# Hybrid block: gated linear attention, SB attention, squared-ReLU MLP

A Trainium2 kernel in Tile, and a series of changes to it. Each change is traced through the code, then its result is given.

The kernel normalises and transposes `x`, projects it, runs a gated linear attention by chunk (`gla_core`) and a second attention by head pair (`sb_step`), mixes both through sigmoid gates, and ends with a squared-ReLU MLP. Most float32 matmul operands are split into a `hi` and a `lo` part, and `mm3` adds three matmuls into one PSUM bank; the MLP products are combined by sums and differences so that seven replace eight. PE does matmuls and transposes, ScalarE and VectorE evacuate PSUM and split, GpSimd takes some elementwise work, and DMAs move weights and DRAM intermediates. Buffers are tagged slots in pools: `x0` to `x3` of `xlow`, the `raw`, `whi` and `wlo` rings, and eight PSUM banks in the last phases (`mm` 4, `tr` 2, `fill` 2). Tracked reads and writes and slot releases keep the data in order, since a tile takes its slot at its first write and frees it after its last user.

## The inputs

The reference program's inputs, by name, type and shape:

~~~text
x: float32 [1, 1024, 1024]
norm_mix: float32 [1, 1024]
w_in: float32 [1, 1024, 6672]
w_gate_up: float32 [1, 16, 512]
b_gate_up: float32 [1, 512]
gla_norm: float32 [1, 256]
w_proj_sb: float32 [1, 512, 1024]
w_proj_gla: float32 [1, 1024, 1024]
w_out: float32 [1, 1024, 1024]
norm_mlp: float32 [1, 1024]
w_ff1: float32 [1, 1024, 4096]
w_ff2: float32 [1, 4096, 1024]
norm_final: float32 [1024]
~~~

## The kernel

This version passes the check below. Parts that the changes do not touch are left out, as marked.

~~~python
from contextlib import ExitStack
import concourse.bass as bass
import concourse.tile as tile
from concourse import mybir
from concourse.masks import make_identity
from concourse._compat import with_exitstack
F32 = mybir.dt.float32
F32R = mybir.dt.float32r
I32 = mybir.dt.int32
AF = mybir.ActivationFunctionType
ALU = mybir.AluOpType
PSUM = bass.MemoryType.PSUM
DRAM = bass.MemoryType.DRAM
P = 128
T = 1024
D = 1024
NT = T // P
KT = D // P
HALF = 512
FF = 4096
NF = FF // P
EPS = 1e-6
SB_PAIRS = 4
SB_D = 64
G_HEADS = 4
DV = 256
RANK = 16
TAU = 16.0
LEVELS = (64, 32, 16, 8, 4, 2)
GLA_FILL = (1, 1, 0, 1, 1, 0, 1, 3)
VG_AHEAD = 1
VG_START = 2
MASK_AFTER = 4
WG_AFTER = 2
SB_GATES = (3, 2, 3)
SB_FILL = ((0, 1, 3, 2, 1, 2, 0, 1), (0, 1, 3, 1, 1, 1, 1, 1), (0, 1, 2, 2, 1, 2, 1, 1), (0, 2, 2, 2, 3, 1, 1, 1))
SBQ, SBK, SBV = 0, 512, 1024
GQ, GK, GV, GO, GL = 1536, 2048, 2560, 3584, 4608
GATE_A, GATE_B = 4624, 5648
@with_exitstack
def hybrid_block_kernel(ctx, tc, x, norm_mix, w_in, w_gate_up, b_gate_up, gla_norm, w_proj_sb, w_proj_gla,
# ... lines 42 to 46 left out
    const = ctx.enter_context(tc.tile_pool(name="const", bufs=1))
    wp = ctx.enter_context(tc.tile_pool(name="wp", bufs=2))
    dram = ctx.enter_context(tc.tile_pool(name="dram", bufs=1, space=DRAM))
    small = ctx.enter_context(tc.tile_pool(name="small", bufs=4))
    nc.scalar.preload_act_table_set("natural_log_exp_and_others")
    ident = const.tile([P, P], F32, name="ident")
    make_identity(nc, ident)
    mhalf = const.tile([P, 1], F32, name="mhalf")
    nc.vector.memset(mhalf, -0.5)
    one = const.tile([P, 1], F32, name="one")
    nc.vector.memset(one, 1.0)
    mix_b = dram.tile([KT, P, T], F32, name="mix_b")
    gate_a = dram.tile([KT, P, T], F32, name="gate_a")
    gate_b = dram.tile([KT, P, T], F32, name="gate_b")
    o_gla = dram.tile([KT, P, T], F32, name="o_gla")
    x2_d = [dram.tile([P, D], F32, name=f"x2_d{tt}") for tt in range(NT)]
    def split_sb(hi, lo, src, hi_eng, lo_eng=nc.vector):
        if hi_eng is nc.scalar:
            nc.scalar.copy(out=hi, in_=src)
        else:
            hi_eng.tensor_copy(out=hi, in_=src)
        lo_eng.tensor_tensor(out=lo, in0=src, in1=hi.bitcast(F32), op=ALU.subtract)
    def load_w(shape, pieces, pool=None, tag="w", lo_eng=nc.vector, bufs=2):
        pool = pool or wp
        raw = wp.tile(shape, F32, tag="raw", name="raw", bufs=2)
        for dst, src in pieces(raw):
            nc.sync.dma_start(out=dst, in_=src)
        hi = pool.tile(shape, F32R, tag=tag + "hi", name="whi", bufs=bufs)
        lo = pool.tile(shape, F32R, tag=tag + "lo", name="wlo", bufs=bufs)
        split_sb(hi, lo, raw, nc.scalar, lo_eng)
        return hi, lo
    def load_cols(w, c0, nk=KT):
        return load_w([P, nk, P], lambda r: [(r, w[:, c0:c0 + P].rearrange("(k p) c -> p k c", p=P))])
    def load_nat(w, c0, pool=None, tag="w", lo_eng=nc.vector):
        return [load_w([P, 4, DV], lambda r: [(r, w[kh * 512:(kh + 1) * 512, c0:c0 + DV].rearrange("(k p) c -> p k c", p=P))],
                       pool=pool, tag=tag, lo_eng=lo_eng)
                for kh in range(2)]
    rstd_ins = []
    def rstd_of(ss, n):
        ms = small.tile([P, 1], F32, tag="ms", name="ms")
        if n == 1:
            nc.vector.tensor_scalar(out=ms, in0=ss, scalar1=EPS, scalar2=None, op0=ALU.add)
        else:
            nc.vector.scalar_tensor_tensor(out=ms, in0=ss[:, 0:1], scalar=EPS, in1=ss[:, 1:2], op0=ALU.add, op1=ALU.add)
        r = small.tile([P, 1], F32, tag="rstd", name="rstd")
        rstd_ins.append(nc.gpsimd.tensor_tensor(out=r, in0=ms, in1=mhalf, op=ALU.pow).ins)
        return r
    def square_sum(out, in_, ss, n):
        return nc.scalar.activation(out=out, in_=in_, func=AF.Square, scale=float(n) ** -0.5, accum_out=ss).ins
    def mm3(ps, sh, sl, mh, ml, first, last):
        nc.tensor.matmul(ps, lhsT=sh, rhs=mh, start=first, stop=False)
        nc.tensor.matmul(ps, lhsT=sh, rhs=ml, start=False, stop=False)
        nc.tensor.matmul(ps, lhsT=sl, rhs=mh, start=False, stop=last)
    big = ctx.enter_context(tc.tile_pool(name="big", bufs=1))
    def big_tiles(shape, name):
        return [tuple(big.tile(shape, F32R, tag=f"big_{t}{i}", name=f"{name}_{t}{i}") for t in ("hi", "lo")) for i in range(2)]
    ht = big_tiles([P, KT, HALF], "ht")
    ps_fill = ctx.enter_context(tc.tile_pool(name="ps_fill", bufs=2, space=PSUM))
    ps_stack = ExitStack()
    ps = ps_stack.enter_context(tc.tile_pool(name="ps", bufs=1, space=PSUM))
    def bank(shape, tag, bufs=1, name="bank"):
        return ps.tile(shape, F32, tag=tag, name=name, bufs=bufs)
    def transpose_hl(src, dst, tags, bufs=1):
        for kg in range(2):
            pt = (ps_fill if tags[kg] == "fill" else ps).tile([P, 4, P], F32, tag=tags[kg], name="pt", bufs=bufs)
            for j in range(4):
                nc.tensor.transpose(pt[:, j, :], src[kg][:, j * P:(j + 1) * P], ident)
            hi, lo = dst(kg)
            nc.scalar.copy(out=hi, in_=pt)
            nc.vector.tensor_tensor(out=lo, in0=pt, in1=hi.bitcast(F32), op=ALU.subtract)
    def proj_t(w, half):
        whi, wlo = w
        acc = ps_fill.tile([P, HALF], F32, tag="fill", name="mmt")
        hh, hl = ht[half]
        for k in range(KT):
            mm3(acc, whi[:, k, :], wlo[:, k, :], hh[:, k, :], hl[:, k, :], k == 0, k == KT - 1)
        return acc
    def proj_n(w, tt, n, ring="mm"):
        if ring == "fill":
            acc = ps_fill.tile([P, n], F32, tag="fill", name="mmn")
        else:
            acc = bank([P, n], "mm", 2, "mmn")
        sl = slice(tt % 4 * P, (tt % 4 + 1) * P)
        hh, hl = ht[tt // 4]
        per = KT // len(w)
        for k in range(KT):
            whi, wlo = w[k // per]
            mm3(acc, hh[:, k, sl], hl[:, k, sl], whi[:, k % per, :], wlo[:, k % per, :], k == 0, k == KT - 1)
        return acc
    stage = ctx.enter_context(tc.tile_pool(name="stage", bufs=2))
    fillers = []
    def fill(n=1):
        for _ in range(min(n, len(fillers))):
            fillers.pop(0)()
    def queue_unit(load, halves):
        w = []
        def half_unit(i):
            if not w:
                w.append(load())
            halves(w[0], i)
        for i in range(2):
            fillers.append(lambda i=i: half_unit(i))
    def queue_gate(c0, dst):
        def halves(w, half):
            acc = proj_t(w, half)
            raw = stage.tile([P, HALF], F32, tag="gate", name="gate", bufs=2)
            nc.scalar.copy(out=raw, in_=acc)
            nc.sync.dma_start(out=dst[:, half * HALF:(half + 1) * HALF], in_=raw)
        queue_unit(lambda: load_cols(w_in, c0), halves)
    gates = [(GATE_B + ct * P, gate_b[ct]) for ct in range(KT)] + [(GATE_A + ct * P, gate_a[ct]) for ct in range(KT)]
    gla_stack = ExitStack()
    gc = gla_stack.enter_context(tc.tile_pool(name="gc", bufs=1))
    gw = gla_stack.enter_context(tc.tile_pool(name="gw", bufs=1))
    NLEV = 7
    glow = gc.tile([96, T], F32R, name="glow")
    nc.gpsimd.memset(glow.bitcast(F32), 0.0)
    g_mix = []
    x_tiles = []
    norm_ins = dict(act=[], dve=[])
    def load_x(tt):
        halves = []
        for j in range(2):
            xt = gw.tile([P, HALF], F32, tag="lev", name="xt", bufs=NLEV)
            nc.sync.dma_start(out=xt, in_=x[tt * P:(tt + 1) * P, j * HALF:(j + 1) * HALF])
            halves.append(xt)
        x_tiles.append(halves)
    def norm_in(tt):
        halves = x_tiles[tt]
        ss = small.tile([P, 2], F32, tag="ss2", name="ss2")
        for j in range(2):
            junk = gw.tile([P, HALF], F32, tag="tmp", name="junk", bufs=2)
            ins = square_sum(junk, halves[j], ss[:, j:j + 1], D)
        norm_ins["act"].append(ins)
        r = rstd_of(ss, 2)
        for j in range(2):
            ins = nc.vector.scalar_tensor_tensor(out=halves[j], in0=halves[j], scalar=r, in1=g_mix[j], op0=ALU.mult, op1=ALU.mult)
        norm_ins["dve"].append(ins.ins)
        sl = slice(tt % 4 * P, (tt % 4 + 1) * P)
        hh, hl = ht[tt // 4]
        transpose_hl(halves, lambda kg: (hh[:, kg * 4:kg * 4 + 4, sl], hl[:, kg * 4:kg * 4 + 4, sl]),
                     (("sc", "tr"), ("st", "o"))[tt % 2])
    def load_vo(h, j, lo_eng=nc.vector):
        def pieces(r):
            rows = slice(2 * j * P, 2 * (j + 1) * P)
            return [(r[:, :, i * DV:(i + 1) * DV], w_in[rows, c0 + h * DV:c0 + (h + 1) * DV].rearrange("(k p) c -> p k c", p=P))
                    for i, c0 in enumerate((GV, GO))]
        return load_w([P, 2, 2 * DV], pieces, pool=gw, tag="wvo", lo_eng=lo_eng, bufs=4)
    load_x(0)
    for j in range(2):
        g = gw.tile([P, HALF], F32, tag="cs", name="g_mix", bufs=2)
# ... lines 197 to 208 left out
    with tc.issue_after(norm_ins["act"][WG_AFTER]):
        bias_g = gc.tile([P, G_HEADS], F32, name="bias_g")
        nc.scalar.dma_start(out=bias_g, in_=b_gate_up[0].rearrange("(h p) -> p h", p=P))
        gain = gc.tile([P, 2], F32, name="gain")
        nc.scalar.dma_start(out=gain, in_=gla_norm[0].rearrange("(j p) -> p j", p=P))
        wg_raw = gw.tile([96, 512], F32, tag="lev", name="wg_raw", bufs=NLEV)
# ... lines 215 to 217 left out
    with tc.issue_after(norm_ins["dve"][WG_AFTER]):
        wg = gc.tile([96, 512], F32R, name="wg")
# ... lines 220 to 222 left out
    with tc.issue_after(rstd_ins[MASK_AFTER]):
        for H in (32, 16, 8, 4, 2, 1):
            nb = 64 // H
            mf = gw.tile([P, nb, H], F32, tag="on", name="mf", bufs=2)
# ... lines 227 to 231 left out
            mi = gc.tile([P, nb, H], I32, name=f"mask{H}")
            nc.vector.tensor_copy(out=mi, in_=mf)
            masks[H] = mi
        ones = gc.tile([P, P], F32R, name="ones")
        nc.gpsimd.memset(ones.bitcast(F32), 1.0)
    keep = gc.tile([P, 4, P], F32, name="keep")
    nc.gpsimd.memset(keep, 1.0)
    nc.gpsimd.memset(keep[:, :, 0:1], 0.0)
    wl_raw = gw.tile([P, KT, RANK], F32, tag="on", name="wl_raw", bufs=2)
    nc.scalar.dma_start(out=wl_raw, in_=w_in[:, GL:GL + RANK].rearrange("(k p) c -> p k c", p=P))
    wl = gw.tile([P, KT, 48], F32R, tag="lev", name="wl", bufs=NLEV)
    nc.gpsimd.memset(wl.bitcast(F32), 0.0)
    split_sb(wl[:, :, 0:RANK], wl[:, :, 32:48], wl_raw, nc.vector)
    def queue_gla_qk(h):
        res = [[None, None], [None, None]]
        def q_half(w, half):
            q1 = gw.tile([P, 4, 192], F32, tag="q1", name="q1", bufs=2)
            acc = proj_t(w, half)
            nc.scalar.mul(out=q1[:, :, 64:192], in_=acc.rearrange("p (c t) -> p c t", t=P), mul=float(P) ** -0.5)
            res[half][0] = q1
        def k_half(w, half):
            kT = gw.tile([P, 4, P], F32, tag="kT", name="kT", bufs=2)
            acc = proj_t(w, half)
            nc.scalar.copy(out=flat(kT), in_=acc)
            res[half][1] = kT
# ... lines 257 to 261 left out
    def flat(ap):
        return ap.rearrange("p c t -> p (c t)")
    def gla_pre(h, half, q1, kT):
        qv = q1[:, :, 64:192]
        cs = gw.tile([P, 4, P], F32, tag="cs", name="cs", bufs=2)
# ... lines 267 to 269 left out
        ab = gw.tile([P, HALF], F32, tag="tmp", name="ab", bufs=2)
# ... lines 271 to 273 left out
        la = gw.tile([P, HALF], F32, tag="la", name="la", bufs=1)
# ... lines 275 to 277 left out
        def fac(out, in_):
            nc.scalar.activation(out=out, in_=in_, func=AF.Exp, scale=1.0 / TAU)
# ... lines 280 to 284 left out
        e0 = gw.tile([P, 4, P], F32, tag="tmp", name="e0", bufs=2)
        fac(e0, cs)
        dec = gw.tile([P, 4], F32, tag="dec", name="dec", bufs=2)
        nc.vector.tensor_copy(out=dec, in_=e0[:, :, P - 1])
        nc.vector.tensor_tensor(out=e0, in0=e0, in1=qv, op=ALU.mult)
        qh_hi = gw.tile([P, 4, P], F32R, tag="qhh", name="qh_hi", bufs=1)
        qh_lo = gw.tile([P, 4, P], F32R, tag="qhl", name="qh_lo", bufs=1)
        split_sb(qh_hi, qh_lo, e0, nc.scalar)
        kh = gw.tile([P, 4, P], F32, tag="tmp", name="kh", bufs=2)
# ... lines 294 to 296 left out
        kt_hi = gw.tile([P, 4, P], F32R, tag="kth", name="kt_hi", bufs=1)
        kt_lo = gw.tile([P, 4, P], F32R, tag="ktl", name="kt_lo", bufs=1)
# ... lines 299 to 304 left out
        for H in LEVELS:
            L = gw.tile([P, 4, P], F32, tag="lev", name=f"lev{H}", bufs=NLEV)
            def blk(ap):
                return ap.rearrange("p c (b two i) -> p c b two i", two=2, i=H)
            def side(ap, r):
                return blk(ap)[:, :, :, r, :]
            def merged(ap, r):
                return flat(ap).rearrange("p (b two i) -> p b two i", two=2, i=H)[:, :, r, :]
# ... lines 313 to 320 left out
        near_hi = gw.tile([P, 4, 192], F32R, tag="nrh", name="near_hi", bufs=1)
        near_lo = gw.tile([P, 4, 192], F32R, tag="nrl", name="near_lo", bufs=1)
# ... lines 323 to 325 left out
    def gla_vg(c, w):
        both = proj_n(w, c, 2 * DV)
        acc, psg = both[:, 0:DV], both[:, DV:2 * DV]
        v_hi = gw.tile([P, DV], F32R, tag="vhi", name="v_hi", bufs=3)
        v_lo = gw.tile([P, DV], F32R, tag="vlo", name="v_lo", bufs=3)
        nc.scalar.copy(out=v_hi, in_=acc)
        nc.vector.tensor_tensor(out=v_lo, in0=acc, in1=v_hi.bitcast(F32), op=ALU.subtract)
        sg = gw.tile([P, DV], F32, tag="silu", name="sg", bufs=3)
# ... lines 334 to 340 left out
    def gla_core(h, c, pre, vg):
        v_hi, v_lo, sg = vg
        lev, dec = pre["lev"], pre["dec"]
        (qh_hi, qh_lo), (kt_hi, kt_lo) = pre["qh"], pre["kt"]
        j = c % 4
        sc = bank([P, HALF], "sc", 1, "sc")
        for i, H in enumerate(LEVELS[1:]):
            right = lev[H][:, j, :].rearrange("p (b two i) -> p b two i", two=2, i=H)[:, :, 1, :]
            nc.tensor.matmul(sc[:P - H, i * 64:(i + 1) * 64], lhsT=lev[H][:, j, :P - H], rhs=right, start=True, stop=True)
        nc.tensor.matmul(sc[:, 320:512], lhsT=ones, rhs=pre["near"][0][:, j, :], start=True, stop=False)
        nc.tensor.matmul(sc[:, 320:512], lhsT=ones, rhs=pre["near"][1][:, j, :], start=False, stop=True)
        pst = bank([P, HALF], "st", 1, "pst")
        p64, pk = pst[0:64, 256:320], pst[:, 0:DV]
        nc.tensor.matmul(pst[:, 256:320], lhsT=lev[64][:, j, :], rhs=lev[64][:, j, 64:128], start=True, stop=True)
        sT = gw.tile([P, P], F32, tag="sT", name="sT", bufs=2)
        nc.vector.tensor_tensor(out=sT, in0=sc[:, 384:512], in1=ident, op=ALU.mult)
        nc.scalar.copy(out=sT[0:64, 64:128], in_=p64)
        for i, H in enumerate((32, 16, 8, 4, 2, 1)):
            dst = sT.rearrange("p (b two i) -> p b two i", two=2, i=H)[:, :, 1, :]
            src = sc[:, i * 64:(i + 1) * 64].rearrange("p (b i) -> p b i", i=H)
            nc.vector.copy_predicated(out=dst[:P - H], mask=masks[H][:P - H], data=src[:P - H])
        s_hi = gw.tile([P, P], F32R, tag="shi", name="s_hi", bufs=2)
        s_lo = gw.tile([P, P], F32R, tag="slo", name="s_lo", bufs=2)
        split_sb(s_hi, s_lo, sT, nc.scalar)
        state = carry.get("state")
        po = bank([P, DV], "o", 1, "po")
        if c > 0:
            mm3(po, qh_hi[:, j, :], qh_lo[:, j, :], state[1], state[2], True, False)
        mm3(po, s_hi, s_lo, v_hi, v_lo, c == 0, True)
        if c < NT - 1:
            mm3(pk, kt_hi[:, j, :], kt_lo[:, j, :], v_hi, v_lo, True, True)
            sn = gw.tile([P, DV], F32, tag="state", name="sn", bufs=2)
            if c == 0:
                nc.scalar.copy(out=sn, in_=pk)
            else:
                nc.vector.scalar_tensor_tensor(out=sn, in0=state[0], scalar=dec[:, j:j + 1], in1=pk,
                                               op0=ALU.mult, op1=ALU.add)
            n_hi = gw.tile([P, DV], F32R, tag="sthi", name="n_hi", bufs=2)
            n_lo = gw.tile([P, DV], F32R, tag="stlo", name="n_lo", bufs=2)
            split_sb(n_hi, n_lo, sn, nc.scalar)
            carry["state"] = (sn, n_hi, n_lo)
        on = gw.tile([P, DV], F32, tag="on", name="on", bufs=2)
        ss = small.tile([P, 1], F32, tag="ss", name="ss")
# ... lines 384 to 391 left out
        if c % 2 == 1:
            ot = gw.tile([P, 2, 256], F32, tag="ot", name="ot", bufs=2)
# ... lines 394 to 401 left out
    for half in range(2):
# ... lines 403 to 407 left out
        gl = gw.tile([P, HALF], F32, tag="la", name="gl", bufs=1)
# ... lines 409 to 443 left out
    xlow = ctx.enter_context(tc.tile_pool(name="xlow", bufs=1))
    o_sb = [xlow.tile([P, T], F32, tag=f"x{p}", name=f"o_sb{p}") for p in range(SB_PAIRS)]
    sb_stack = ExitStack()
    sp = sb_stack.enter_context(tc.tile_pool(name="sp", bufs=1))
    ps = sb_stack.enter_context(tc.tile_pool(name="ps_sb", bufs=1, space=PSUM))
    rows = (slice(0, 64), slice(64, 128))
    def queue_sb_values(g, res):
        w = []
        def value(tt):
            if not w:
                w.append(load_nat(w_in, SBV + g * DV))
            acc = proj_n(w[0], tt, DV, "fill")
            v2 = sp.tile([P, 4, 2, SB_D], F32R, tag="v2", name="v2", bufs=10)
            src = acc.rearrange("p (h d) -> p h d", d=SB_D)
            nc.scalar.copy(out=v2[:, :, 0, :], in_=src)
            nc.vector.tensor_tensor(out=v2[:, :, 1, :], in0=src, in1=v2[:, :, 0, :].bitcast(F32), op=ALU.subtract)
            res.insert(0, v2)
        return [lambda tt=tt: (value(tt + 1), value(tt)) for tt in range(NT - 2, -1, -2)]
    def queue_sb_qk(p):
        qs, ks, kl = [], [], []
        def q_half(w, half):
            if not qs:
                qs.extend(sp.tile([P, T], F32R, tag=f"qs{e}", name="qs", bufs=2) for e in range(2))
            sl = slice(half * HALF, (half + 1) * HALF)
            acc = proj_t(w, half)
            for e in range(2):
                me, other = rows[e], rows[1 - e]
                nc.scalar.copy(out=qs[e][me, sl], in_=acc[me, :])
                nc.vector.tensor_tensor(out=qs[e][other, sl], in0=acc[me, :], in1=qs[e][me, sl].bitcast(F32),
                                        op=ALU.subtract)
        def k_half(w, half):
            if not ks:
                ks.extend(sp.tile([P, T], F32R, tag=f"ks{e}", name="ks", bufs=2) for e in range(2))
                kl.extend(sp.tile([P, T], F32R, tag=f"kl{e}", name="kl", bufs=2) for e in range(2))
# ... lines 478 to 490 left out
    def sb_step(p, tp, e, qk, vs):
# ... lines 492 to 495 left out
        for i in range(2):
# ... lines 497 to 499 left out
            beta = sp.tile([P, width], F32, tag=f"beta{i}", name="beta", bufs=2)
            fail = sp.tile([P, width], F32, tag=f"fail{i}", name="fail", bufs=1)
# ... lines 502 to 519 left out
        for j0 in range(0, nblk, 2):
            pt = bank([P, 2, 2, P], "tr", 2, "ptw")
            w_hi = sp.tile([P, 2, 2, P], F32R, tag="w_hi", name="w_hi", bufs=2)
            w_lo = sp.tile([P, 2, 2, P], F32R, tag="w_lo", name="w_lo", bufs=2)
# ... lines 524 to 545 left out
    def sb_core(p, qk, vs, n_must):
        steps = [(tp, e) for tp in reversed(range(NT // 2)) for e in range(2)]
        given = 0
        for (tp, e), n in zip(steps, SB_FILL[p]):
            sb_step(p, tp, e, qk, vs)
            fill(n)
            given += n
        fill(n_must - given)
# ... lines 554 to 575 left out
    def load_b(half):
        bt.append(tuple(big.tile([P, KT, HALF], F32R, tag=f"big_{t}{half}", name=f"bt_{t}{half}") for t in ("hi", "lo")))
        for k in range(0, KT, 2):
            raw = wp.tile([P, 2, HALF], F32, tag="raw", name="raw", bufs=2)
            nc.sync.dma_start(out=raw, in_=o_gla[k:k + 2, :, half * HALF:(half + 1) * HALF].rearrange("k p t -> p k t"))
            split_sb(bt[half][0][:, k:k + 2, :], bt[half][1][:, k:k + 2, :], raw, nc.scalar)
    def queue_b(ct):
        def halves(w, half):
# ... lines 584 to 586 left out
            sg = stage.tile([P, HALF], F32, tag="gate", name="sg", bufs=2)
            nc.sync.dma_start(out=sg, in_=gate_b[ct][:, sl])
            nc.scalar.activation(out=sg, in_=sg, func=AF.Sigmoid)
            acc = ps_fill.tile([P, HALF], F32, tag="fill", name="pb")
# ... lines 591 to 597 left out
    for ct in range(KT):
        queue_b(ct)
    for i in range(0, len(fillers), 4):
        fillers[i:i + 4] = [fillers[i + j] for j in (0, 2, 1, 3)]
    fillers[:0] = late
    sb_core(SB_PAIRS - 1, qk, vals[1], 0)
    sb_stack.close()
    ps = ctx.enter_context(tc.tile_pool(name="ps2", bufs=1, space=PSUM))
    wo_stack = ExitStack()
    wo_pool = wo_stack.enter_context(tc.tile_pool(name="wo_pool", bufs=1, side="right"))
    wo = []
    def load_wo(pool, k):
        raw = wp.tile([P, D], F32, tag="raw", name="raw", bufs=2)
        load = nc.sync.dma_start(out=raw, in_=w_out[k * P:(k + 1) * P, :]).ins
        hi, lo = (pool.tile([P, D], F32R, name=f"wo_{t}{k}") for t in ("hi", "lo"))
        split_sb(hi, lo, raw, nc.scalar)
        wo.append((hi, lo))
        return load
    mixt = big_tiles([P, 4, KT, P], "mixt")
    with tc.tile_pool(name="ap", bufs=1) as ap:
        oa_hi = ap.tile([P, SB_PAIRS, T], F32R, name="oa_hi")
        oa_lo = ap.tile([P, SB_PAIRS, T], F32R, name="oa_lo")
        for k in range(SB_PAIRS):
            for half in range(2):
                sl = slice(half * HALF, (half + 1) * HALF)
                split_sb(oa_hi[:, k, sl], oa_lo[:, k, sl], o_sb[k][:, sl], nc.scalar)
        fill(len(fillers))
        for ct in range(KT):
            if 1 < ct < 6:
                load_wo(wo_pool, ct - 2)
            whi, wlo = load_cols(w_proj_sb, ct * P, nk=4)
            for half in range(2):
                sl = slice(half * HALF, (half + 1) * HALF)
                ma = ap.tile([P, HALF], F32, tag="ma", name="ma", bufs=3)
                mb = ap.tile([P, HALF], F32, tag="mb", name="mb", bufs=3)
                nc.sync.dma_start(out=ma, in_=gate_a[ct][:, sl])
                nc.scalar.activation(out=ma, in_=ma, func=AF.Sigmoid)
                nc.sync.dma_start(out=mb, in_=mix_b[ct][:, sl])
                acc = bank([P, HALF], "mm", 4, "pa")
                for k in range(SB_PAIRS):
                    mm3(acc, whi[:, k, :], wlo[:, k, :], oa_hi[:, k, sl], oa_lo[:, k, sl], k == 0, k == SB_PAIRS - 1)
                nc.vector.tensor_tensor(out=ma, in0=acc, in1=ma, op=ALU.mult)
                nc.vector.tensor_tensor(out=ma, in0=ma, in1=mb, op=ALU.add)
                hi, lo = (m[:, :, ct, :] for m in mixt[half])
                m3 = ma.rearrange("p (a t) -> p a t", t=P)
                split_sb(hi, lo, m3, nc.scalar)
    x2 = []
    col_halves = (slice(0, HALF), slice(HALF, D))
    c_lo, c_hi = col_halves
    def load_x2(tt):
        x2.append(xlow.tile([P, D], F32, tag=f"x{tt % 4}", name=f"x2_{tt}"))
        return nc.sync.dma_start(out=x2[tt], in_=x[tt * P:(tt + 1) * P, :])
    def load_g(src):
        g = []
        for sl in col_halves:
            g.append(stage.tile([P, HALF], F32, tag="gate", name="g_row", bufs=2))
            nc.sync.dma_start(out=g[-1], in_=src[sl].partition_broadcast(P))
        return g
    def add(out, in0, in1, eng=nc.vector):
        eng.tensor_tensor(out=out, in0=in0, in1=in1, op=ALU.add)
    def sub(out, in0, in1, eng=nc.vector):
        eng.tensor_tensor(out=out, in0=in0, in1=in1, op=ALU.subtract)
    def bank4(n, name):
        pool = ps_fill if n % 2 else ps
        return pool.tile([P, HALF], F32, tag="fill" if n % 2 else "tr", name=name, bufs=2)
    fp = ctx.enter_context(tc.tile_pool(name="fp", bufs=1))
    hp_stack = ExitStack()
    hp = hp_stack.enter_context(tc.tile_pool(name="hp", bufs=1))
    def fp_half(tag, bufs=2):
        return fp.tile([P, HALF], F32, tag=tag, name=tag, bufs=bufs)
    def norm_tiles(tt):
        if tt >= 6:
            return [x2[tt][:, sl] for sl in col_halves]
        if tt in (2, 3):
            return [fp_half("a21"), fp_half("s1")]
        hn = hp.tile([P, D], F32, tag="hn", name="hn", bufs=4)
        return [hn[:, sl] for sl in col_halves]
    wo_pool = wo_stack.enter_context(tc.tile_pool(name="wo_pool2", bufs=1, side="right"))
    for k in range(4, KT):
        last_load = load_wo(wo_pool, k)
    with tc.issue_after(last_load):
        for tt in range(4):
            load_x2(tt)
        g_mlp = load_g(norm_mlp[0])
    hns = []
    parts = []
    for t2 in range(NT // 2):
        accs = []
        todo = [(tt, ch) for tt in (2 * t2, 2 * t2 + 1) for ch in range(2)]
        for tt, ch in todo:
            accs.append(bank([P, HALF], "mm", 4, "pw"))
        order = [(k, i) for k in range(KT) for i in range(4)] if t2 == 0 else [(k, i) for i in range(4) for k in range(KT)]
        for k, i in order:
            tt, ch = todo[i]
            mh, ml = mixt[tt // 4]
            sl = col_halves[ch]
            mm3(accs[i], mh[:, tt % 4, k, :], ml[:, tt % 4, k, :], wo[k][0][:, sl], wo[k][1][:, sl], k == 0, k == KT - 1)
        for tt in (2 * t2, 2 * t2 + 1):
            sums = small.tile([P, 2], F32, tag="ss2", name="sums")
            for ch, sl in enumerate(col_halves):
                add(x2[tt][:, sl], accs[(tt % 2) * 2 + ch], x2[tt][:, sl])
                square_sum(accs[(tt % 2) * 2 + ch], x2[tt][:, sl], sums[:, ch:ch + 1], D)
            hn = norm_tiles(tt)
            nc.sync.dma_start(out=x2_d[tt], in_=x2[tt])
            r = rstd_of(sums, 2)
            for ch, sl in enumerate(col_halves):
                nc.vector.scalar_tensor_tensor(out=hn[ch], in0=x2[tt][:, sl], scalar=r, in1=g_mlp[ch],
                                               op0=ALU.mult, op1=ALU.mult)
            hns.append(hn)
            if tt < 4:
                load_x2(tt + 4)
        if t2 == 1:
            ha, hb = (big.tile([P, 4, KT, P], F32R, tag=f"big_{t}0", name=f"h2t_{t}") for t in ("hi", "lo"))
            for tt in range(4):
                transpose_hl(hns[tt],
                             lambda kg: (ha[:, tt, kg * 4:kg * 4 + 4, :], hb[:, tt, kg * 4:kg * 4 + 4, :]), ("tr", "fill"), 2)
        for tt in range(2 * t2, 2 * t2 + 2):
            if tt < 4:
                continue
            h0, h1 = hns[tt - 4], hns[tt]
            st = hp.tile([P, HALF], F32, tag="st", name="st", bufs=2) if tt < 6 else fp_half("s2")
            sub(h0[0], h0[0], h1[0])
            sub(st, h1[1], h0[0])
            add(h1[0], h1[0], h1[1], nc.vector if tt < 6 else nc.gpsimd)
            sub(h0[1], h0[1], st)
            parts.append((st, h0[0], h1[0], h1[1], h0[1]))
    wo_stack.close()
    sop_stack = ExitStack()
    sop = sop_stack.enter_context(tc.tile_pool(name="sop", bufs=1, side="right"))
    sbig = [big.tile([P, 2, 4, 4, P], F32R, tag=f"big_{t}1", name=f"s_{t}") for t in ("hi", "lo")]
    s_ops = [tuple(b[:, i] for b in sbig) for i in range(2)]
    s_ops += [tuple(sop.tile([P, 4, 4, P], F32R, name=f"s_{t}{i}") for t in ("hi", "lo")) for i in range(2, 5)]
    n_tr = 0
    def transpose_parts(js):
        nonlocal n_tr
        for j in js:
            for o in range(5):
                pt = bank4(n_tr, "pt").rearrange("p (k c) -> p k c", c=P)
                n_tr += 1
                for k in range(4):
                    nc.tensor.transpose(pt[:, k, :], parts[j][o][:, k * P:(k + 1) * P], ident)
                hi, lo = (t[:, j] for t in s_ops[o])
                nc.scalar.copy(out=hi, in_=pt)
                sub(lo, pt, hi.bitcast(F32))
    def op_k(o):
        if o == "A11":
            return lambda k: (ha[:, :, k, :], hb[:, :, k, :])
        if o == "A12":
            return lambda k: (ha[:, :, 4 + k, :], hb[:, :, 4 + k, :])
        return lambda k: tuple(t[:, :, k, :] for t in s_ops[("S2", "S3", "S1", "A22", "S4").index(o)])
    n_pr = 0
    def product(w, o):
        nonlocal n_pr, n_tr
        if n_pr % 2:
            acc = bank4(n_tr, "pq")
            n_tr += 1
        else:
            acc = bank([P, HALF], "mm", 4, "pq")
        n_pr += 1
        mv = op_k(o)
        for k in range(4):
            mh, ml = mv(k)
            mm3(acc, w[0][:, k, :], w[1][:, k, :], mh, ml, k == 0, k == 3)
        return acc
    pools2 = [wp]
    n_st = [0, 0]
    def ring(shape, dtype, kind):
        i = kind == "raw"
        pool = pools2[n_st[i] % len(pools2)]
        if kind != "whi":
            n_st[i] += 1
        return pool.tile(shape, dtype, tag=kind, name=kind, bufs=2)
    def pair(srcs):
        whi = ring([P, 2, 4, P], F32R, "whi")
        wlo = ring([P, 2, 4, P], F32R, "wlo")
        if srcs[0].shape[1] == 2:
            split_sb(whi, wlo, srcs[0], nc.scalar)
        else:
            for i, src in enumerate(srcs):
                split_sb(whi[:, i], wlo[:, i], src, nc.scalar)
        return [(whi[:, i], wlo[:, i]) for i in range(2)]
    aops = {o: dram.tile([NF // 2, P, HALF], F32, name=f"aop_{o}") for o in ("A11", "A12", "A22", "S1", "S2", "S3", "S4")}
    n_low = 0
    def low_tile(shape, name):
        nonlocal n_low
        n_low += 1
        return xlow.tile(shape, F32, tag=f"x{(n_low - 1) % 4}", name=name)
    def ff1_first(g, w):
        c = low_tile([P, 2, HALF], "c11")
        nc.scalar.copy(out=c[:, 1], in_=product(w[0], "A11"))
        add(c[:, 0], product(w[1], "A12"), c[:, 1])
        return c
    lead = []
    def ff1_lead(g):
        raw = wp.tile([P, 2, 4, P], F32, tag="raw", name="raw", bufs=2)
        nc.sync.dma_start(out=raw, in_=w_ff1[:, g * 2 * P:(g * 2 + 1) * P].rearrange("(h k p) c -> p h k c", p=P, h=2))
        lead.append(ff1_first(g, pair((raw,))))
    def temp(tag, shape=(P, HALF)):
        return sop.tile(list(shape), F32, tag=tag, name=tag)
    def ff1_prep(g):
        raw = []
        for kh in range(2):
            raw.append(ring([P, 4, 2 * P], F32, "raw"))
            nc.sync.dma_start(out=raw[kh], in_=w_ff1[kh * HALF:(kh + 1) * HALF, g * 2 * P:(g + 1) * 2 * P]
                              .rearrange("(k p) c -> p k c", p=P))
        b11, b12 = raw[0][:, :, :P], raw[0][:, :, P:]
        b21, b22 = raw[1][:, :, :P], raw[1][:, :, P:]
        w1 = pair((b11, b21)) if g >= LEAD else None
        ta = temp("ta", (P, 2, 4, P))
        sub(ta[:, 1], b12, b11, nc.gpsimd)
        sub(ta[:, 0], b22, ta[:, 1], nc.gpsimd)
        wt = pair((ta,))
        tb = temp("tb", (P, 2, 4, P))
        sub(tb[:, 0], b22, b12, nc.gpsimd)
        sub(tb[:, 1], b21, ta[:, 0], nc.gpsimd)
        return w1, wt, tb, b22
    def ff1(g, w1, wt, tb, b22):
        def relu_sq(c):
            nc.vector.scalar_tensor_tensor(out=c, in0=c, scalar=0.0, in1=c, op0=ALU.max, op1=ALU.mult)
        def store(o, c):
            nc.sync.dma_start(out=aops[o][g], in_=c)
        c = lead[g] if g < LEAD else ff1_first(g, w1)
        a11, u2 = c[:, 0], c[:, 1]
        relu_sq(a11)
        store("A11", a11)
        add(u2, product(wt[0], "S2"), u2)
        pc = product(wt[1], "S1")
        p5 = temp("p5")
        nc.scalar.copy(out=p5, in_=pc)
        add(p5, p5, u2, nc.gpsimd)
        t3_, t4_ = pair((tb,))
        u3 = temp("u3")
        add(u3, product(t3_, "S3"), u2)
        d = low_tile([P, 2, HALF], "c2")
        a12, a22 = d[:, 0], d[:, 1]
        add(a22, pc, u3)
        relu_sq(a22)
        store("A22", a22)
        w22 = pair((b22,))[0]
        a21 = fp_half("a21")
        add(a21, product(t4_, "A22"), u3)
        relu_sq(a21)
        s1 = fp_half("s1")
        add(s1, a21, a22, nc.gpsimd)
        store("S1", s1)
        sub(a21, a11, a21, nc.gpsimd)
        store("S3", a21)
        s2 = fp_half("s2")
        sub(s2, s1, a11, nc.gpsimd)
        store("S2", s2)
        add(a12, product(w22, "S4"), p5)
        relu_sq(a12)
        store("A12", a12)
        s4 = fp_half("s4", 1)
        sub(s4, a12, s2, nc.gpsimd)
        store("S4", s4)
    LEAD = 3
    ff1_lead(0)
    transpose_parts((0, 1))
    hp_stack.close()
    pools2.append(ctx.enter_context(tc.tile_pool(name="s2", bufs=1)))
    n_st = [1, 1]
    ready = ff1_prep(0)
    ff1_lead(1)
    transpose_parts((2,))
    ff1_lead(2)
    transpose_parts((3,))
    for g in range(NF // 2):
        ff1(g, *(ready if g == 0 else ff1_prep(g)))
    sop_stack.close()
    r3_stack = ctx.enter_context(tc.tile_pool(name="r3", bufs=1, side="right"))
    xf = ctx.enter_context(tc.tile_pool(name="xf", bufs=1))
    def resident(name, pool, tags):
        return [pool.tile([P, 8, HALF], F32, tag=t, name=f"{name}{i}") for i, t in enumerate(tags)]
    def load_b(out, kk, dd, k):
        f = 2 * k + kk
        nc.sync.dma_start(out=out, in_=w_ff2[f * P:(f + 1) * P, col_halves[dd]])
    NK = NF // 2
    TAIL = 3
    n_ring = 0
    def product2(n, o, b_of, tail=False):
        nonlocal n_ring
        accs = [bank([P, HALF], "mm", 4, "pp") if n % 2 == 0 else bank4(i, "pp") for i in range(4)]
        held = []
        for k in range(NK):
            pool = pools2[n_ring % 2]
            n_ring += 1
            raw = pool.tile([P, 2, HALF], F32, tag="raw", name="raw", bufs=2)
# ... lines 886 to 888 left out
            hi = pool.tile([P, 2, HALF], F32R, tag="whi", name="whi", bufs=2)
            lo = pool.tile([P, 2, HALF], F32R, tag="wlo", name="wlo", bufs=2)
# ... lines 891 to 906 left out
    def streamed(kk, dd):
        return lambda k, raw: load_b(raw, kk, dd, k)
# ... lines 909 to 911 left out
    def at(r, k):
        return r[k // 8][:, k % 8]
    def b11(k, raw):
        load_b(at(r1, k), 0, 0, k)
        return at(r1, k)
    def t1(k, raw):
        load_b(at(r2, k), 0, 1, k)
        sub(at(r1, k), at(r2, k), at(r1, k))
        return at(r1, k)
    def t2(k, raw):
        load_b(at(r3, k), 1, 1, k)
        sub(at(r1, k), at(r3, k), at(r1, k))
        return at(r1, k)
    def t3(k, raw):
        sub(at(r2, k), at(r3, k), at(r2, k))
        return at(r2, k)
    def t4(k, raw):
        load_b(raw, 1, 0, k)
        sub(at(r1, k), raw, at(r1, k))
        return at(r1, k)
    u = [fp_half(t) for t in ("a21", "s1") for _ in range(2)]
    v = xf.tile([P, 4, HALF], F32, name="v")
    xh = xf.tile([P, 4, D], F32, name="x3_0")
    x3 = [xh[:, i] for i in range(4)]
    def load_x3(tt):
        nc.sync.dma_start(out=x3[tt], in_=x2_d[tt])
    def b11x(k, raw):
        if k % 4 == 3:
            load_x3(k // 4)
        return b11(k, raw)
    def t3x(k, raw):
        if k % 4 == 0:
            tt = 4 + k // 4
            x3.append(low_tile([P, D], f"x3_{tt}"))
            load_x3(tt)
        return t3(k, raw)
# ... lines 948 to 970 left out
    def finish(tt, acc, ch):
        xt = x3[tt]
        tsl = slice(tt * P, (tt + 1) * P)
        sums = small.tile([P, 2], F32, tag="ss2", name="sums")
# ... lines 975 to 991 left out
_INS = ['x', 'norm_mix', 'w_in', 'w_gate_up', 'b_gate_up', 'gla_norm', 'w_proj_sb', 'w_proj_gla', 'w_out',
        'norm_mlp', 'w_ff1', 'w_ff2', 'norm_final']
_OUTS = [((1, 1024, 1024), 'float32')]
def kernel(**inputs):
# ... lines 996 to 1002 left out
    for name in _INS:
        a = _np.ascontiguousarray(inputs[name])
        arrays[f"in_{name}_dram"] = a
        args.append(nc.dram_tensor(f"in_{name}_dram", a.shape, _mybir.dt.from_np(a.dtype), kind="ExternalInput").ap())
    for i, (shape, dtype) in enumerate(_OUTS):
        dt = _mybir.dt.from_np(_np.dtype(dtype))
        args.append(nc.dram_tensor(f"out_{i}_dram", shape, dt, kind="ExternalOutput").ap())
# ... lines 1010 to 1014 left out
~~~

## The check

Each version is built for the chip and then run in the instruction-level simulator with its race detector on. The run must end, and the outputs must be finite and agree with the reference within bounds. A version can fail by a data race (a PSUM bank conflict among them), a semaphore race, a deadlock, NaN or inf, wrong values, a read of memory that it has not written, or a refusal by the build. The simulator fills memory that was never written with NaN and refuses most reads of bytes that still belong to an earlier tile. Tile gives a tile its slot at its first write; tiles of one tag take their slots in the order in which the code first writes them, while other ready work may be reordered; a deadlock over slots is found when the kernel is built.

## Change 1, to the kernel above

~~~diff
--- before.py
+++ after.py
@@ -694,11 +694,14 @@
             mm3(accs[i], mh[:, tt % 4, k, :], ml[:, tt % 4, k, :], wo[k][0][:, sl], wo[k][1][:, sl], k == 0, k == KT - 1)
         for tt in (2 * t2, 2 * t2 + 1):
             sums = small.tile([P, 2], F32, tag="ss2", name="sums")
+            hn = norm_tiles(tt)
             for ch, sl in enumerate(col_halves):
-                add(x2[tt][:, sl], accs[(tt % 2) * 2 + ch], x2[tt][:, sl])
-                square_sum(accs[(tt % 2) * 2 + ch], x2[tt][:, sl], sums[:, ch:ch + 1], D)
-            hn = norm_tiles(tt)
-            nc.sync.dma_start(out=x2_d[tt], in_=x2[tt])
+                acc = accs[(tt % 2) * 2 + ch]
+                add(x2[tt][:, sl], acc, x2[tt][:, sl])
+                last_square = square_sum(hn[ch], x2[tt][:, sl], sums[:, ch:ch + 1], D)
+            last_store = nc.sync.dma_start(out=x2_d[tt], in_=x2[tt]).ins
+            if tt == 4:
+                hold = (last_square, last_store)
             r = rstd_of(sums, 2)
             for ch, sl in enumerate(col_halves):
                 nc.vector.scalar_tensor_tensor(out=hn[ch], in0=x2[tt][:, sl], scalar=r, in1=g_mlp[ch],
~~~

The change calls `norm_tiles` before the residual add, writes the elementwise output of `square_sum` to `hn[ch]` instead of the PSUM accumulator, and records `hold`. Two things are to be checked: whether for every `tt` the buffer behind `hn[ch]` may be overwritten before `x2[tt]` is stored and normalised, and whether the `hn`, `a21` and `s1` slots are free at their earlier first write.

`norm_tiles` gives `hp` tiles for tt 0, 1, 4 and 5, and `a21` with `s1` for tt 2 and 3. For tt 6 and 7 it returns `[x2[tt][:, sl] for sl in col_halves]`, so there `hn[ch]` is the same memory as `x2[tt][:, sl]`. The new `square_sum(hn[ch], x2[tt][:, sl], ...)` is an activation with `func=AF.Square` and `scale=float(n) ** -0.5`, n = 1024. Its output x²/1024 replaces the residual sum in place. `accum_out` still receives the right sum.

The store to `x2_d[tt]` follows in the code and reads the squares, and so does `scalar_tensor_tensor`, which normalises them. Ordering is kept throughout; it is the contents that are lost. `load_x3` later reads `x2_d[6]` and `x2_d[7]` back as the residual.

The earlier first writes are harmless. `hn` has four tiles in four slots, and `a21` and `s1` have two tiles each so far, in two slots. Rows 768 to 1023 nevertheless carry squares in place of the residual, both on the direct path and into the MLP.

Verdict: it gives wrong values.

Result: the version gave wrong values.

~~~text
output 0 (1, 1024, 1024): relative error 6.971e-01 (under 2e-2 is asked for); farthest at (0, 799, 250): 86.08708953857422 for -6.6969780921936035
~~~

## Change 2, to the kernel above

~~~diff
--- before.py
+++ after.py
@@ -618,9 +618,10 @@
         oa_hi = ap.tile([P, SB_PAIRS, T], F32R, name="oa_hi")
         oa_lo = ap.tile([P, SB_PAIRS, T], F32R, name="oa_lo")
         for k in range(SB_PAIRS):
-            for half in range(2):
-                sl = slice(half * HALF, (half + 1) * HALF)
-                split_sb(oa_hi[:, k, sl], oa_lo[:, k, sl], o_sb[k][:, sl], nc.scalar)
+            fill(len(fillers) - 2 if k == 0 else 1)
+            raw = wp.tile([P, T], F32, tag="raw", name="raw", bufs=2)
+            nc.sync.dma_start(out=raw, in_=o_sb[k])
+            split_sb(oa_hi[:, k, :], oa_lo[:, k, :], raw, nc.scalar)
         fill(len(fillers))
         for ct in range(KT):
             if 1 < ct < 6:
@@ -667,7 +668,8 @@
         return fp.tile([P, HALF], F32, tag=tag, name=tag, bufs=bufs)
     def norm_tiles(tt):
         if tt >= 6:
-            return [x2[tt][:, sl] for sl in col_halves]
+            hn = xlow.tile([P, D], F32, tag=f"x{tt - 6}", name="hn_low")
+            return [hn[:, sl] for sl in col_halves]
         if tt in (2, 3):
             return [fp_half("a21"), fp_half("s1")]
         hn = hp.tile([P, D], F32, tag="hn", name="hn", bufs=4)
@@ -694,11 +696,14 @@
             mm3(accs[i], mh[:, tt % 4, k, :], ml[:, tt % 4, k, :], wo[k][0][:, sl], wo[k][1][:, sl], k == 0, k == KT - 1)
         for tt in (2 * t2, 2 * t2 + 1):
             sums = small.tile([P, 2], F32, tag="ss2", name="sums")
+            hn = norm_tiles(tt)
             for ch, sl in enumerate(col_halves):
-                add(x2[tt][:, sl], accs[(tt % 2) * 2 + ch], x2[tt][:, sl])
-                square_sum(accs[(tt % 2) * 2 + ch], x2[tt][:, sl], sums[:, ch:ch + 1], D)
-            hn = norm_tiles(tt)
-            nc.sync.dma_start(out=x2_d[tt], in_=x2[tt])
+                acc = accs[(tt % 2) * 2 + ch]
+                add(x2[tt][:, sl], acc, x2[tt][:, sl])
+                last_square = square_sum(hn[ch], x2[tt][:, sl], sums[:, ch:ch + 1], D)
+            last_store = nc.sync.dma_start(out=x2_d[tt], in_=x2[tt]).ins
+            if tt == 4:
+                hold = (last_square, last_store)
             r = rstd_of(sums, 2)
             for ch, sl in enumerate(col_halves):
                 nc.vector.scalar_tensor_tensor(out=hn[ch], in0=x2[tt][:, sl], scalar=r, in1=g_mlp[ch],
~~~

The change copies `o_sb` through `raw` by DMA between the last fillers, gives `norm_tiles` new `hn_low` tiles for `tt >= 6`, and sends the squares to `hn`. Two things are to be checked: whether `x2[4]` and `x2[5]` have no pending reader when `hn_low` takes `x0` and `x1`, and whether `low_tile` can obtain those slots without blocking the transposes of `parts` that read `hn_low`.

`load_x2` tags by `tt % 4`, one slot per tag, so `x2[4]` holds `x0` and `x2[5]` holds `x1`. After their loads, their users are the residual `add`, the square, the store and the normalising `scalar_tensor_tensor`, all at `t2 == 2`. `hns[4]` and `hns[5]` are `hp` tiles, so `parts` reads neither `x2` tile. The first write of `hn_low` is the square at `t2 == 3`; it waits for those users, which need nothing from tt 6. That square leaves `x2[6]` and `x2[7]` intact for their stores. Each `raw` copy of `o_sb` is freed by its own `split_sb`.

The lead `c11` tiles take `x0`, `x1`, `x2`. The first two wait for transposes of `parts[2]` and `parts[3]`, which stand later in the code. Meanwhile their four products keep two of four `mm` banks, one of two `tr` and one of two `fill`. The transposes alternate over the other `tr` and `fill` slots and evacuate into `s_ops`. The third lead's A12 product passes through that `fill` slot between the transposes of `parts[2]` and `parts[3]`, and the slot of its `c11` needs only `x2[6]` finished. PE order is not fixed here, so the transposes run as ready work and release `hn_low`.

Verdict: it passes the check.

Result: the version passed the check.

## Change 3, on top of change 2

~~~diff
--- before.py
+++ after.py
@@ -618,10 +618,9 @@
         oa_hi = ap.tile([P, SB_PAIRS, T], F32R, name="oa_hi")
         oa_lo = ap.tile([P, SB_PAIRS, T], F32R, name="oa_lo")
         for k in range(SB_PAIRS):
-            fill(len(fillers) - 2 if k == 0 else 1)
-            raw = wp.tile([P, T], F32, tag="raw", name="raw", bufs=2)
-            nc.sync.dma_start(out=raw, in_=o_sb[k])
-            split_sb(oa_hi[:, k, :], oa_lo[:, k, :], raw, nc.scalar)
+            for half in range(2):
+                sl = slice(half * HALF, (half + 1) * HALF)
+                split_sb(oa_hi[:, k, sl], oa_lo[:, k, sl], o_sb[k][:, sl], nc.scalar)
         fill(len(fillers))
         for ct in range(KT):
             if 1 < ct < 6:
@@ -723,7 +722,7 @@
             st = hp.tile([P, HALF], F32, tag="st", name="st", bufs=2) if tt < 6 else fp_half("s2")
             sub(h0[0], h0[0], h1[0])
             sub(st, h1[1], h0[0])
-            add(h1[0], h1[0], h1[1], nc.vector if tt < 6 else nc.gpsimd)
+            add(h1[0], h1[0], h1[1])
             sub(h0[1], h0[1], st)
             parts.append((st, h0[0], h1[0], h1[1], h0[1]))
     wo_stack.close()
@@ -733,17 +732,15 @@
     s_ops = [tuple(b[:, i] for b in sbig) for i in range(2)]
     s_ops += [tuple(sop.tile([P, 4, 4, P], F32R, name=f"s_{t}{i}") for t in ("hi", "lo")) for i in range(2, 5)]
     n_tr = 0
-    def transpose_parts(js):
+    def transpose_part(j, o):
         nonlocal n_tr
-        for j in js:
-            for o in range(5):
-                pt = bank4(n_tr, "pt").rearrange("p (k c) -> p k c", c=P)
-                n_tr += 1
-                for k in range(4):
-                    nc.tensor.transpose(pt[:, k, :], parts[j][o][:, k * P:(k + 1) * P], ident)
-                hi, lo = (t[:, j] for t in s_ops[o])
-                nc.scalar.copy(out=hi, in_=pt)
-                sub(lo, pt, hi.bitcast(F32))
+        pt = bank4(n_tr, "pt").rearrange("p (k c) -> p k c", c=P)
+        n_tr += 1
+        for k in range(4):
+            nc.tensor.transpose(pt[:, k, :], parts[j][o][:, k * P:(k + 1) * P], ident)
+        hi, lo = (t[:, j] for t in s_ops[o])
+        nc.scalar.copy(out=hi, in_=pt)
+        sub(lo, pt, hi.bitcast(F32))
     def op_k(o):
         if o == "A11":
             return lambda k: (ha[:, :, k, :], hb[:, :, k, :])
@@ -751,6 +748,14 @@
             return lambda k: (ha[:, :, 4 + k, :], hb[:, :, 4 + k, :])
         return lambda k: tuple(t[:, :, k, :] for t in s_ops[("S2", "S3", "S1", "A22", "S4").index(o)])
     n_pr = 0
+    def product_steps(w, o):
+        acc = bank([P, HALF], "mm", 4, "pq")
+        mv = op_k(o)
+        for k in range(4):
+            (wh, wl_), (mh, ml) = (t[:, k, :] for t in w), mv(k)
+            for i, (st_, mv_) in enumerate(((wh, mh), (wh, ml), (wl_, mh))):
+                nc.tensor.matmul(acc, lhsT=st_, rhs=mv_, start=k == 0 and i == 0, stop=k == 3 and i == 2)
+                yield acc
     def product(w, o):
         nonlocal n_pr, n_tr
         if n_pr % 2:
@@ -786,17 +791,30 @@
     def low_tile(shape, name):
         nonlocal n_low
         n_low += 1
-        return xlow.tile(shape, F32, tag=f"x{(n_low - 1) % 4}", name=name)
+        return xlow.tile(shape, F32, tag=f"x{(n_low + 1) % 4}", name=name)
     def ff1_first(g, w):
         c = low_tile([P, 2, HALF], "c11")
         nc.scalar.copy(out=c[:, 1], in_=product(w[0], "A11"))
         add(c[:, 0], product(w[1], "A12"), c[:, 1])
         return c
     lead = []
-    def ff1_lead(g):
+    def lead_weights(g):
         raw = wp.tile([P, 2, 4, P], F32, tag="raw", name="raw", bufs=2)
         nc.sync.dma_start(out=raw, in_=w_ff1[:, g * 2 * P:(g * 2 + 1) * P].rearrange("(h k p) c -> p h k c", p=P, h=2))
-        lead.append(ff1_first(g, pair((raw,))))
+        return pair((raw,))
+    def lead_steps():
+        w = lead_weights(0)
+        for g in range(LEAD):
+            c = low_tile([P, 2, HALF], "c11")
+            lead.append(c)
+            for acc in product_steps(w[0], "A11"):
+                yield
+            nc.scalar.copy(out=c[:, 1], in_=acc)
+            nxt = lead_weights(g + 1) if g + 1 < LEAD else None
+            for acc in product_steps(w[1], "A12"):
+                yield
+            add(c[:, 0], acc, c[:, 1])
+            w = nxt
     def temp(tag, shape=(P, HALF)):
         return sop.tile(list(shape), F32, tag=tag, name=tag)
     def ff1_prep(g):
@@ -833,8 +851,11 @@
         t3_, t4_ = pair((tb,))
         u3 = temp("u3")
         add(u3, product(t3_, "S3"), u2)
-        d = low_tile([P, 2, HALF], "c2")
-        a12, a22 = d[:, 0], d[:, 1]
+        if g:
+            d = low_tile([P, 2, HALF], "c2")
+            a12, a22 = d[:, 0], d[:, 1]
+        else:
+            a12, a22 = (stage.tile([P, HALF], F32, tag="gate", name="c2", bufs=2) for _ in range(2))
         add(a22, pc, u3)
         relu_sq(a22)
         store("A22", a22)
@@ -856,17 +877,21 @@
         s4 = fp_half("s4", 1)
         sub(s4, a12, s2, nc.gpsimd)
         store("S4", s4)
-    LEAD = 3
-    ff1_lead(0)
-    transpose_parts((0, 1))
-    hp_stack.close()
-    pools2.append(ctx.enter_context(tc.tile_pool(name="s2", bufs=1)))
-    n_st = [1, 1]
-    ready = ff1_prep(0)
-    ff1_lead(1)
-    transpose_parts((2,))
-    ff1_lead(2)
-    transpose_parts((3,))
+    LEAD = 4
+    with tc.issue_after(hold[0]), tc.issue_after(hold[1]):
+        steps = lead_steps()
+        with tc.manual_schedule(engines={mybir.EngineType.PE}):
+            for n in range(20):
+                if n == 10:
+                    hp_stack.close()
+                    pools2.append(ctx.enter_context(tc.tile_pool(name="s2", bufs=1)))
+                    n_st[:] = [1, 1]
+                    ready = ff1_prep(0)
+                transpose_part(n // 5, n % 5)
+                for _ in range(24 * LEAD // 20 + (n % 5 != 0)):
+                    next(steps, None)
+            for _ in steps:
+                pass
     for g in range(NF // 2):
         ff1(g, *(ready if g == 0 else ff1_prep(g)))
     sop_stack.close()
~~~

The change splits `o_sb` directly, interleaves the products of four leads with the part transposes in a manual PE order, shifts `low_tile`'s tags, and takes `c2` from `stage` for `g == 0`. Two things are to be checked: whether each `c11` slot held by `hn_low` is freed by transposes the PE order can reach, and whether no transpose after `hp_stack.close()` at `n == 10` reads an `hp` tile.

The leads make `n_low` 1 to 4, so `x{(n_low + 1) % 4}` gives `x2`, `x3`, `x0`, `x1`. `x2[6]` and `x2[7]` leave `x2` and `x3` once stored and normalised. `hn_low` keeps `x0` until transposes n = 12 and 13, and `x1` until n = 17 and 18. Each n takes four or five lead matmuls, 24 per five n, which is one lead using two of the four `mm` banks. Leads 0 and 1 drain without any of those transposes, so lead 2 at n = 10 and lead 3 at n = 15 find banks. PE then passes n = 13 and n = 18, since transposes use only `tr` and `fill`, which `product_steps` never takes.

The `hp` tiles are `hn` for tt 0, 1, 4, 5 and `st` for tt 4, 5. Among the parts they occur only in `parts[0]` and `parts[1]`, read at n = 0 to 9. The later parts hold `s2`, `a21`, `s1` and `hn_low`.

At `g == 0`, `c2` takes the two `gate` slots that `g_mlp` leaves after tt 7. At g = 1, 2, 3 `c2` takes slots of leads consumed one step earlier, and from g = 4 on `c11` and `c2` take two different tags. The two `hold` instructions belong to tt 4 and need nothing from the block that is issued after them.

Verdict: it passes the check.

Result: the version passed the check.

## Change 4, on top of change 3

~~~diff
--- before.py
+++ after.py
@@ -851,11 +851,8 @@
         t3_, t4_ = pair((tb,))
         u3 = temp("u3")
         add(u3, product(t3_, "S3"), u2)
-        if g:
-            d = low_tile([P, 2, HALF], "c2")
-            a12, a22 = d[:, 0], d[:, 1]
-        else:
-            a12, a22 = (stage.tile([P, HALF], F32, tag="gate", name="c2", bufs=2) for _ in range(2))
+        d = low_tile([P, 2, HALF], "c2")
+        a12, a22 = d[:, 0], d[:, 1]
         add(a22, pc, u3)
         relu_sq(a22)
         store("A22", a22)
~~~

The change removes the `g == 0` case in `ff1`, so `a12` and `a22` always come from `low_tile` rather than from the `gate` slots of `stage`. Two things are to be checked: whether the tag that `c2` receives at `g == 0` can be released by its earlier holder before `a22` is written, and whether the shifted tag rotation keeps later `c11` and `c2` tiles off slots still needed.

Four lead `c11` tiles have advanced `n_low` to 4 with tags `x2`, `x3`, `x0`, `x1`. The `c2` of `g == 0` is the fifth call, so its tag is `x{(5 + 1) % 4}`, that is `x2`, a single slot held by `lead[0]`. In `ff1(0)` the line `a11, u2 = c[:, 0], c[:, 1]` names that same tile. It is still read by `sub(a21, a11, a21, nc.gpsimd)` and by `sub(s2, s1, a11, nc.gpsimd)`.

The second of these reads `s1`, which `add(s1, a21, a22, nc.gpsimd)` writes from `a22`. The first write of `a22` is `add(a22, pc, u3)`, and it needs the `x2` slot. So `a22` waits for `lead[0]` to be released, the release waits for `s2`, `s2` waits for `s1`, and `s1` waits for `a22`. The circle is closed with one slot.

The rotation repeats the fault: `c2` at g = 1, 2, 3 would fall on `x3`, `x0`, `x1`, each that step's own lead. From g = 4 on, `c11` and `c2` take two different tags. The circle at `g == 0` is met first, as every later step follows it through `p5` and `u3`.

Verdict: it deadlocks.

Result: the version deadlocked.

~~~text
DeadlockException: Deadlock detected!
Tile c2_10644 (needed by I-10645, InstTensorTensor from kernel.py::657) is waiting for a slot of tag 'x2' of pool 'xlow' (bufs=1); all of that tag's slots are held by c11_10307.
Tile p5_10738 (needed by I-10739, InstTensorCopy from kernel.py::849) is waiting for a slot of tag 'p5' (without tag= or offset=, a tile's tag is its name) of pool 'sop' (bufs=1); all of that tag's slots are held by p5_10622.
Tile u3_10745 (needed by I-10759, InstTensorTensor from kernel.py::657) is waiting for a slot of tag 'u3' (without tag= or offset=, a tile's tag is its name) of pool 'sop' (bufs=1); all of that tag's slots are held by u3_10629.
[cut]
~~~

## Change 5, on top of change 3

~~~diff
--- before.py
+++ after.py
@@ -791,7 +791,7 @@
     def low_tile(shape, name):
         nonlocal n_low
         n_low += 1
-        return xlow.tile(shape, F32, tag=f"x{(n_low + 1) % 4}", name=name)
+        return xlow.tile(shape, F32, tag=f"x{(n_low - 1) % 4}", name=name)
     def ff1_first(g, w):
         c = low_tile([P, 2, HALF], "c11")
         nc.scalar.copy(out=c[:, 1], in_=product(w[0], "A11"))
~~~

The change alters `low_tile`'s tag expression, so that the four lead `c11` tiles take `x0`, `x1`, `x2`, `x3` in that order. Two things are to be checked: whether the four `mm` banks let the fixed PE order reach the transposes that release `hn_low` from `x0` and `x1`, and whether each `c2` tile in `ff1` gets a slot whose earlier holder is finished.

`hn_low` for tt 6 and 7 holds `x0` and `x1`, one slot each. It is read by transposes o = 2 and 3 of `parts[2]` and `parts[3]`, at n = 12, 13 and n = 17, 18. With `x{(n_low - 1) % 4}` lead 0 wants `x0` and lead 1 wants `x1`. PE order is fixed by `tc.manual_schedule`, and each five n hold 24 lead matmuls, so leads 0 and 1 are multiplied at n = 0 to 9. Their four products fill all four `mm` banks.

A bank is freed by `nc.scalar.copy(out=c[:, 1], in_=acc)` or `add(c[:, 0], acc, c[:, 1])`, and both write a `c11`. At n = 10, after `transpose_part(2, 0)`, PE must issue lead 2's first matmul, which needs a fifth bank. That waits for a copy into `x0` or `x1`, which waits for `hn_low`, which waits for transposes n = 12 onward. Those stand behind the stalled matmul on PE, so the circle is closed.

The `c2` tiles would be in order: g = 1, 2, 3 take `x0`, `x1`, `x2` from leads consumed one step earlier. The schedule never gets that far.

Verdict: it deadlocks.

Result: the version deadlocked.

~~~text
DeadlockException: Deadlock detected!
Tile c11_10307 (needed by I-10335, InstTensorCopy from kernel.py::812) is waiting for a slot of tag 'x0' of pool 'xlow' (bufs=1); all of that tag's slots are held by hn_low_10237.
Tile c11_10377 (needed by I-10405, InstTensorCopy from kernel.py::812) is waiting for a slot of tag 'x1' of pool 'xlow' (bufs=1); all of that tag's slots are held by hn_low_10250.
Tile pq_10466 (needed by I-10467, InstMatmult from kernel.py::757) is waiting for a slot of tag 'mm' of pool 'ps2' (bufs=4); all of that tag's slots are held by pq_10308, pq_10342, pq_10378, pq_10412.
Tile whi_10649 (needed by I-10651, InstTensorCopy from kernel.py::65) is waiting for a slot of tag 'whi' (without tag= or offset=, a tile's tag is its name) of pool 'wp' (bufs=2); all of that tag's slots are held by whi_10408, whi_10496.
[cut]
~~~

## Change 6, to the kernel above

~~~diff
--- before.py
+++ after.py
@@ -667,7 +667,8 @@
         return fp.tile([P, HALF], F32, tag=tag, name=tag, bufs=bufs)
     def norm_tiles(tt):
         if tt >= 6:
-            return [x2[tt][:, sl] for sl in col_halves]
+            hn = xlow.tile([P, D], F32, tag=f"x{tt - 6}", name="hn_low")
+            return [hn[:, sl] for sl in col_halves]
         if tt in (2, 3):
             return [fp_half("a21"), fp_half("s1")]
         hn = hp.tile([P, D], F32, tag="hn", name="hn", bufs=4)
~~~

The change makes `norm_tiles` return halves of a new `xlow` tile `hn_low`, tagged `x0` or `x1`, for `tt >= 6` instead of halves of `x2[tt]`. Two things are to be checked: whether the last readers of `x2[4]` and `x2[5]` finish before `hn_low` is first written, and whether the `c11` tiles given `x0` and `x1` can wait for the transposes reading `hn_low` without a cycle.

At `t2 == 2` the tiles `x2[4]` and `x2[5]` hold `x0` and `x1`. They are used by the `add`, the square into `accs`, the store to `x2_d` and the `scalar_tensor_tensor` into an `hp` tile `hn`. No later line reads them, since `parts` uses `hns`. At tt 6 and 7 the first write of `hn_low` is the normalising `scalar_tensor_tensor`. It waits for those earlier users, and none of them depends on tt 6 or 7. `load_x2` has no further tile to place in these tags.

`hn_low` is then `h1` in `parts[2]` and `parts[3]`. The leads' `c11` tiles take `x0`, `x1`, `x2`; the first two wait for these transposes. Lead 0's products sit in one `mm` and one `tr` bank, lead 1's in one `mm` and one `fill`. That leaves a `tr` and a `fill` slot, which the transposes alternate over and empty into `s_ops` without needing the first two `c11`. Lead 2's A12 product takes that `fill` slot between the transposes of `parts[2]` and `parts[3]`, and lead 2's `x2` slot is free once `x2[6]` is stored and normalised. Ready transposes may pass the waiting copies, so both slots are released and no circle forms.

Verdict: it passes the check.

Result: the version passed the check.
